# Cross-channel sums of the conv branch's layer norm moved from the vector engine to TensorE accumulation, with gain and bias folded into fewer instructions

A Trainium2 kernel in raw Bass, reviewed for correctness before it was run.

## The reference

~~~python
import math
import jax, jax.numpy as jnp
from jax import lax
import numpy as np
D_MODEL = 1024
BATCH = 1
SEQ = 512
DEPTH = 1
CONV_WIDTH = D_MODEL // 2
CONV_KERNEL = 31
N_HEADS = 8
HEAD_DIM = 64
ATT_WIDTH = N_HEADS * HEAD_DIM
N_BRANCH = 2
D_FF = -(-8 * D_MODEL // (3 * 256)) * 256
IN_COLS = 2 * CONV_WIDTH + 3 * ATT_WIDTH + N_BRANCH * D_MODEL
Q_BLOCK = 128
EPS = 1e-6
def rmsnorm(x, g):
    xf = x.astype(jnp.float32)
    y = xf * lax.rsqrt(jnp.mean(xf * xf, axis=-1, keepdims=True) + EPS)
    return (y * g.astype(jnp.float32)).astype(x.dtype)
def layernorm(x, g, b):
    xf = x.astype(jnp.float32)
    mu = jnp.mean(xf, axis=-1, keepdims=True)
    xc = xf - mu
    y = xc * lax.rsqrt(jnp.mean(xc * xc, axis=-1, keepdims=True) + EPS)
    return (y * g.astype(jnp.float32) + b.astype(jnp.float32)).astype(x.dtype)
def causal_depthwise_conv(u, w, b):
    ch = u.shape[-1]
    y = lax.conv_general_dilated(
        u, w[:, None, :].astype(u.dtype), window_strides=(1,), padding=[(CONV_KERNEL - 1, 0)],
        dimension_numbers=("NWC", "WIO", "NWC"), feature_group_count=ch)
    return y + b
def stick_breaking_attention(q, k, v):
    s_len = q.shape[1]
    scale = 1.0 / math.sqrt(q.shape[-1])
    qf = q.astype(jnp.float32) * scale
    kf = k.astype(jnp.float32)
    vf = v.astype(jnp.float32)
    outs = []
    for start in range(0, s_len, Q_BLOCK):
        end = start + Q_BLOCK
        z = jnp.einsum("bqhd,bkhd->bhqk", qf[:, start:end], kf[:, :end])
        t_idx = start + jnp.arange(Q_BLOCK)[:, None]
        s_idx = jnp.arange(end)[None, :]
        causal = s_idx < t_idx
        log_keep = jnp.where(causal, jax.nn.log_sigmoid(-z), 0.0)
        log_after = lax.cumsum(log_keep, axis=3, reverse=True) - log_keep
        a = jnp.where(causal, jnp.exp(jax.nn.log_sigmoid(z) + log_after), 0.0)
        outs.append(jnp.einsum("bhqk,bkhd->bqhd", a, vf[:, :end]))
    return jnp.concatenate(outs, axis=1).astype(q.dtype)
def hybrid_mixer(h, w_in, conv_w, conv_b, conv_ln_g, conv_ln_b, w_conv_out, w_att_out, w_o):
    b, s, _ = h.shape
    proj = h @ w_in
    glu_in, qkv, gates = jnp.split(proj, [2 * CONV_WIDTH, 2 * CONV_WIDTH + 3 * ATT_WIDTH], axis=-1)
    u_val, u_gate = jnp.split(glu_in, 2, axis=-1)
    u = u_val * jax.nn.sigmoid(u_gate)
    u = causal_depthwise_conv(u, conv_w, conv_b)
    u = jax.nn.silu(layernorm(u, conv_ln_g, conv_ln_b))
    y_conv = u @ w_conv_out
    qkv = qkv.reshape(b, s, 3, N_HEADS, HEAD_DIM)
    o = stick_breaking_attention(qkv[:, :, 0], qkv[:, :, 1], qkv[:, :, 2])
    y_att = o.reshape(b, s, ATT_WIDTH) @ w_att_out
    g_conv, g_att = jnp.split(gates, 2, axis=-1)
    merged = jax.nn.sigmoid(g_conv) * y_conv + jax.nn.sigmoid(g_att) * y_att
    return merged @ w_o
def swiglu_ffn(h, w_ffn_in, w_ffn_out):
    gate, up = jnp.split(h @ w_ffn_in, 2, axis=-1)
    return (jax.nn.silu(gate) * up) @ w_ffn_out
def _normal(k, shape, scale):
    return jax.random.normal(k, shape, jnp.float32) * scale
def first_inputs(seed: int = 0) -> dict:
    key = jax.random.key(seed)
    ks = jax.random.split(key, 20)
    D = D_MODEL
    return {
        "x": _normal(ks[0], (BATCH, SEQ, D), 1.0),
        "c": _normal(ks[1], (BATCH, D), 1.0),
        "ada_w": _normal(ks[2], (DEPTH, D, 6 * D), D ** -0.5),
        "ada_b": _normal(ks[3], (DEPTH, 6 * D), 0.02),
        "pre_mix_g": 1.0 + _normal(ks[4], (DEPTH, D), 0.02),
        "post_mix_g": 1.0 + _normal(ks[5], (DEPTH, D), 0.02),
        "pre_ffn_g": 1.0 + _normal(ks[6], (DEPTH, D), 0.02),
        "post_ffn_g": 1.0 + _normal(ks[7], (DEPTH, D), 0.02),
        "w_in": _normal(ks[8], (DEPTH, D, IN_COLS), D ** -0.5),
        "conv_w": _normal(ks[9], (DEPTH, CONV_KERNEL, CONV_WIDTH), CONV_KERNEL ** -0.5),
        "conv_b": _normal(ks[10], (DEPTH, CONV_WIDTH), 0.02),
        "conv_ln_g": 1.0 + _normal(ks[11], (DEPTH, CONV_WIDTH), 0.02),
        "conv_ln_b": _normal(ks[12], (DEPTH, CONV_WIDTH), 0.02),
        "w_conv_out": _normal(ks[13], (DEPTH, CONV_WIDTH, D), CONV_WIDTH ** -0.5),
        "w_att_out": _normal(ks[14], (DEPTH, ATT_WIDTH, D), ATT_WIDTH ** -0.5),
        "w_o": _normal(ks[15], (DEPTH, D, D), D ** -0.5),
        "w_ffn_in": _normal(ks[16], (DEPTH, D, 2 * D_FF), D ** -0.5),
        "w_ffn_out": _normal(ks[17], (DEPTH, D_FF, D), D_FF ** -0.5),
    }
def first_block(x, c, ada_w, ada_b, pre_mix_g, post_mix_g, pre_ffn_g, post_ffn_g, w_in, conv_w, conv_b,
              conv_ln_g, conv_ln_b, w_conv_out, w_att_out, w_o, w_ffn_in, w_ffn_out):
    c_act = jax.nn.silu(c)
    for l in range(DEPTH):
        mod = c_act @ ada_w[l] + ada_b[l]
        sh1, sc1, ga1, sh2, sc2, ga2 = [m[:, None, :] for m in jnp.split(mod, 6, axis=-1)]
        h = rmsnorm(x, pre_mix_g[l]) * (1.0 + sc1) + sh1
        y = hybrid_mixer(h, w_in[l], conv_w[l], conv_b[l], conv_ln_g[l], conv_ln_b[l],
                         w_conv_out[l], w_att_out[l], w_o[l])
        x = x + ga1 * rmsnorm(y, post_mix_g[l])
        h = rmsnorm(x, pre_ffn_g[l]) * (1.0 + sc2) + sh2
        y = swiglu_ffn(h, w_ffn_in[l], w_ffn_out[l])
        x = x + ga2 * rmsnorm(y, post_ffn_g[l])
    return x
FOX_HEADS = 8
FOX_WIDTH = FOX_HEADS * HEAD_DIM
DIFF_HEADS = 4
DIFF_QK_DIM = 64
DIFF_V_DIM = 2 * DIFF_QK_DIM
DIFF_WIDTH = DIFF_HEADS * DIFF_V_DIM
MIX_WIDTH = FOX_WIDTH + DIFF_WIDTH
D_FF_2 = ((8 * D_MODEL + 767) // 768) * 256
BLOCK_Q = 128
NEG_INF = -1e30
SPLIT_SIZES = (
    FOX_WIDTH,
    FOX_WIDTH,
    FOX_WIDTH,
    FOX_HEADS,
    2 * DIFF_HEADS * DIFF_QK_DIM,
    2 * DIFF_HEADS * DIFF_QK_DIM,
    DIFF_WIDTH,
)
IN_WIDTH = sum(SPLIT_SIZES)
def rms_norm(x, g):
    xf = x.astype(jnp.float32)
    y = xf * lax.rsqrt(jnp.mean(xf * xf, axis=-1, keepdims=True) + EPS)
    return (y * g.astype(jnp.float32)).astype(x.dtype)
def alibi_slopes(n):
    return 2.0 ** (-8.0 * jnp.arange(1, n + 1, dtype=jnp.float32) / n)
def fox_attention(q, k, v, log_f):
    b, h, s_len, d = q.shape
    scale = 1.0 / math.sqrt(d)
    c = jnp.cumsum(log_f, axis=-1)
    pos = jnp.arange(s_len)
    def one_block(i):
        t0 = i * BLOCK_Q
        qb = lax.dynamic_slice_in_dim(q, t0, BLOCK_Q, axis=2)
        cb = lax.dynamic_slice_in_dim(c, t0, BLOCK_Q, axis=2)
        tq = t0 + jnp.arange(BLOCK_Q)
        sc = jnp.einsum('bhqd,bhkd->bhqk', qb, k).astype(jnp.float32) * scale
        sc = sc + (cb[..., :, None] - c[..., None, :])
        sc = jnp.where(pos[None, :] <= tq[:, None], sc, NEG_INF)
        p = jax.nn.softmax(sc, axis=-1)
        return jnp.einsum('bhqk,bhkd->bhqd', p.astype(v.dtype), v)
    out = lax.map(one_block, jnp.arange(s_len // BLOCK_Q))
    return jnp.transpose(out, (1, 2, 0, 3, 4)).reshape(b, h, s_len, d)
def diff_attention(q, k, v, lam, slopes):
    b, h, _, s_len, d = q.shape
    dv = v.shape[-1]
    scale = 1.0 / math.sqrt(d)
    pos = jnp.arange(s_len)
    def one_block(i):
        t0 = i * BLOCK_Q
        qb = lax.dynamic_slice_in_dim(q, t0, BLOCK_Q, axis=3)
        tq = t0 + jnp.arange(BLOCK_Q)
        sc = jnp.einsum('bhcqd,bhckd->bhcqk', qb, k).astype(jnp.float32) * scale
        dist = (tq[:, None] - pos[None, :]).astype(jnp.float32)
        sc = sc - slopes[:, None, None, None] * dist
        sc = jnp.where(pos[None, :] <= tq[:, None], sc, NEG_INF)
        p = jax.nn.softmax(sc, axis=-1)
        a = p[:, :, 0] - lam * p[:, :, 1]
        return jnp.einsum('bhqk,bhkd->bhqd', a.astype(v.dtype), v)
    out = lax.map(one_block, jnp.arange(s_len // BLOCK_Q))
    return jnp.transpose(out, (1, 2, 0, 3, 4)).reshape(b, h, s_len, dv)
def second_inputs(seed: int = 0) -> dict:
    key = jax.random.key(seed)
    ks = jax.random.split(key, 16)
    f32 = jnp.float32
    nrm = lambda k, shape, s: jax.random.normal(k, shape, f32) * s
    x = jax.random.normal(ks[0], (BATCH, SEQ, D_MODEL), f32)
    mix_norm_g = 1.0 + nrm(ks[1], (DEPTH, D_MODEL), 0.02)
    w_in = nrm(ks[2], (DEPTH, D_MODEL, IN_WIDTH), D_MODEL ** -0.5)
    b_forget = 3.0 + nrm(ks[3], (DEPTH, FOX_HEADS), 0.5)
    lambda_q1 = nrm(ks[4], (DEPTH, DIFF_QK_DIM), 0.1)
    lambda_k1 = nrm(ks[5], (DEPTH, DIFF_QK_DIM), 0.1)
    lambda_q2 = nrm(ks[6], (DEPTH, DIFF_QK_DIM), 0.1)
    lambda_k2 = nrm(ks[7], (DEPTH, DIFF_QK_DIM), 0.1)
    diff_norm_g = 1.0 + nrm(ks[8], (DEPTH, DIFF_V_DIM), 0.02)
    w_out = nrm(ks[9], (DEPTH, MIX_WIDTH, D_MODEL), MIX_WIDTH ** -0.5)
    ffn_norm_g = 1.0 + nrm(ks[10], (DEPTH, D_MODEL), 0.02)
    w_gate = nrm(ks[11], (DEPTH, D_MODEL, D_FF_2), D_MODEL ** -0.5)
    w_up = nrm(ks[12], (DEPTH, D_MODEL, D_FF_2), D_MODEL ** -0.5)
    w_down = nrm(ks[13], (DEPTH, D_FF_2, D_MODEL), D_FF_2 ** -0.5)
    final_norm_g = 1.0 + nrm(ks[14], (D_MODEL,), 0.02)
    return {"x": x, "mix_norm_g": mix_norm_g, "w_in": w_in, "b_forget": b_forget,
            "lambda_q1": lambda_q1, "lambda_k1": lambda_k1,
            "lambda_q2": lambda_q2, "lambda_k2": lambda_k2,
            "diff_norm_g": diff_norm_g, "w_out": w_out, "ffn_norm_g": ffn_norm_g,
            "w_gate": w_gate, "w_up": w_up, "w_down": w_down,
            "final_norm_g": final_norm_g}
def second_block(x, mix_norm_g, w_in, b_forget, lambda_q1, lambda_k1, lambda_q2,
              lambda_k2, diff_norm_g, w_out, ffn_norm_g, w_gate, w_up, w_down,
              final_norm_g):
    b, s_len, _ = x.shape
    slopes = alibi_slopes(DIFF_HEADS)
    offsets = list(np.cumsum(SPLIT_SIZES)[:-1])
    for l in range(DEPTH):
        h = rms_norm(x, mix_norm_g[l])
        proj = jnp.einsum('bsd,de->bse', h, w_in[l])
        fq, fk, fv, flog, dq, dk, dv = jnp.split(proj, offsets, axis=-1)
        to_heads = lambda t: jnp.transpose(t.reshape(b, s_len, FOX_HEADS, HEAD_DIM), (0, 2, 1, 3))
        log_f = jax.nn.log_sigmoid(flog.astype(jnp.float32) + b_forget[l].astype(jnp.float32))
        log_f = jnp.transpose(log_f, (0, 2, 1))
        fox_out = fox_attention(to_heads(fq), to_heads(fk), to_heads(fv), log_f)
        fox_out = jnp.transpose(fox_out, (0, 2, 1, 3)).reshape(b, s_len, FOX_WIDTH)
        qk_heads = lambda t: jnp.transpose(t.reshape(b, s_len, DIFF_HEADS, 2, DIFF_QK_DIM), (0, 2, 3, 1, 4))
        dv_h = jnp.transpose(dv.reshape(b, s_len, DIFF_HEADS, DIFF_V_DIM), (0, 2, 1, 3))
        lam_init = 0.8 - 0.6 * math.exp(-0.3 * l)
        lam = (jnp.exp(jnp.sum(lambda_q1[l].astype(jnp.float32) * lambda_k1[l].astype(jnp.float32)))
               - jnp.exp(jnp.sum(lambda_q2[l].astype(jnp.float32) * lambda_k2[l].astype(jnp.float32)))
               + lam_init)
        diff_out = diff_attention(qk_heads(dq), qk_heads(dk), dv_h, lam, slopes)
        diff_out = rms_norm(diff_out, diff_norm_g[l]) * (1.0 - lam_init)
        diff_out = jnp.transpose(diff_out, (0, 2, 1, 3)).reshape(b, s_len, DIFF_WIDTH)
        mixed = jnp.concatenate([fox_out, diff_out], axis=-1)
        x = x + jnp.einsum('bse,ed->bsd', mixed, w_out[l])
        h = rms_norm(x, ffn_norm_g[l])
        g = jnp.einsum('bsd,df->bsf', h, w_gate[l])
        u = jnp.einsum('bsd,df->bsf', h, w_up[l])
        x = x + jnp.einsum('bsf,fd->bsd', jax.nn.silu(g) * u, w_down[l])
    return rms_norm(x, final_norm_g)
def setup_inputs(seed=0):
    out = dict(first_inputs(seed))
    for name, value in second_inputs(seed + 1).items():
        if name != "x":
            out[name + "_2"] = value
    return out
def reference(
    x, c, ada_w, ada_b, pre_mix_g, post_mix_g, pre_ffn_g, post_ffn_g, w_in, conv_w, conv_b,
    conv_ln_g, conv_ln_b, w_conv_out, w_att_out, w_o, w_ffn_in, w_ffn_out, mix_norm_g_2, w_in_2,
    b_forget_2, lambda_q1_2, lambda_k1_2, lambda_q2_2, lambda_k2_2, diff_norm_g_2, w_out_2,
    ffn_norm_g_2, w_gate_2, w_up_2, w_down_2, final_norm_g_2,
):
    x = first_block(
        x, c, ada_w, ada_b, pre_mix_g, post_mix_g, pre_ffn_g, post_ffn_g, w_in, conv_w, conv_b,
        conv_ln_g, conv_ln_b, w_conv_out, w_att_out, w_o, w_ffn_in, w_ffn_out,
    )
    return second_block(
        x, mix_norm_g_2, w_in_2, b_forget_2, lambda_q1_2, lambda_k1_2, lambda_q2_2, lambda_k2_2,
        diff_norm_g_2, w_out_2, ffn_norm_g_2, w_gate_2, w_up_2, w_down_2, final_norm_g_2,
    )
_drawn_inputs = setup_inputs
def setup_inputs(seed=0):
    import zlib
    import numpy as np
    out = dict(_drawn_inputs(seed))
    spreads = {}
    factors = {'pre_mix_g': 4.247,
     'post_mix_g': 4.002,
     'pre_ffn_g': 4.256,
     'post_ffn_g': 5.415,
     'conv_b': 4.513,
     'conv_ln_g': 7.31,
     'conv_ln_b': 7.859,
     'mix_norm_g_2': 4.346,
     'lambda_q1_2': 200.0,
     'lambda_k1_2': 4.554,
     'lambda_q2_2': 84.72,
     'lambda_k2_2': 23.272,
     'diff_norm_g_2': 24.225,
     'ffn_norm_g_2': 5.349,
     'final_norm_g_2': 23.182}
    for name, (base, spread) in spreads.items():
        noise = np.random.default_rng([zlib.crc32(name.encode()), seed]).standard_normal(out[name].shape)
        drawn = base * np.exp(spread * noise) if base else spread * noise
        out[name] = __import__('jax').numpy.asarray(drawn.astype(out[name].dtype))
    for name, factor in factors.items():
        out[name] = (out[name] * factor).astype(out[name].dtype)
    return out
~~~

## The kernel before

This version passed the check below.

Parts that the change does not touch are left out, as marked.

~~~python
from contextlib import ExitStack
import concourse.bass as bass
from concourse import mybir
P = 128
D = 1024
SEQ = 512
KT = D // P
NB = SEQ // P
HEADS = 8
HD = 64
CT = 512 // P
TAPS = 31
PAD = TAPS - 1
EARLY_TAPS = 10
FT = 2816 // P
DH = 4
EPS = 1e-6
NEG = -1e30
LAM_INIT = 0.2
SQRT_MAX = 1.8446742e19
MEAN_MAX = 2.65845e36
RING = 4
AHEAD = 2
PANEL = 1024
WIDE = P * NB * (NB + 1) // 2
COLS, NCOLS = {}, 0
for _name, _w in (("ada_b", 48), ("pre_mix_g", KT), ("post_mix_g", KT), ("pre_ffn_g", KT), ("post_ffn_g", KT),
                  ("mix_norm_g_2", KT), ("ffn_norm_g_2", KT), ("final_norm_g_2", KT), ("conv_w", CT * TAPS),
                  ("conv_b", CT), ("conv_ln_g", CT), ("conv_ln_b", CT), ("diff_norm_g_2", 1), ("b_forget_2", 1)):
    COLS[_name] = NCOLS
    NCOLS += _w
STREAM = [("glu", 2, 4, 0), ("qk1", 2, 0, 0), ("v1", 1, 0, 0), ("gates", 4, 0, 0), ("merge", 2, 4, 0),
          ("wo", 2, 4, 0), ("ffn_mod", 2, 4, 0), ("ffn_in1", 9, 0, 0), ("ffn_out1", 5, 0, 2),
          ("qk2", 2, 0, 0), ("flog", 0, 0, 1), ("v2", 1, 0, 0), ("qk3", 2, 0, 0), ("v3", 1, 0, 0),
          ("wout", 2, 0, 0), ("ffn_in2", 11, 0, 0), ("ffn_out2", 5, 0, 2)]
MS_BANK = {1: 7, 2: 7, 3: 7, 4: 0, 5: 7, 6: 7, 7: 0}
FIRST_ADA = 16
BANK = {"glu": 0, "qk1": 4, "v1": 0, "gates": 0, "merge": 4, "wo": 0, "ffn_mod": 0, "ffn_in1": 4, "ffn_out1": 0,
        "flog": 7, "qk2": 0, "v2": 4, "qk3": 0, "v3": 4, "wout": 0, "ffn_in2": 4, "ffn_out2": 0}
class Phase:
    def __init__(self, name, rounds, ada, tail, p0, q0, a0):
        self.name, self.rounds, self.ada, self.tail, self.p0, self.q0, self.a0 = name, rounds, ada, tail, p0, q0, a0
        self.stride = 4 + ada
        self.bank = BANK[name]
        self.p1 = p0 + 4 * rounds + tail
    def q(self, b):
        return self.q0 + (b if b < 4 else self.stride + b - 4)
PH, _p, _q, _a = {}, 0, FIRST_ADA, FIRST_ADA
for _name, _r, _ada, _tail in STREAM:
    PH[_name] = Phase(_name, _r, _ada, _tail, _p, _q, _a)
    _p, _q, _a = _p + 4 * _r + _tail, _q + (4 + _ada) * _r + _tail, _a + _ada * _r
N_PANELS = _p
def build(nc, t):
    f32, f32r, bf16, i32 = mybir.dt.float32, mybir.dt.float32r, mybir.dt.bfloat16, mybir.dt.int32
    ACT, ALU, AX = mybir.ActivationFunctionType, mybir.AluOpType, mybir.AxisListType
    LN_EXP_TABLES = 6
    ctx = ExitStack()
    with ctx:
        top = [(nc.sbuf_base + 31) // 32 * 32]
        def place(name, shape, dt, at=None):
            size = 2 if dt == bf16 else 4
            for s in shape[1:]:
                size *= s
# ... lines 64 to 82 left out
        gain = place("gain", [P, 4, KT], f32)
        ones_d = place("ones_d", [P, P], f32)
        ones_v = place("ones_v", [P, P], f32)
        ident = place("ident", [P, P], f32)
# ... lines 87 to 100 left out
        K = 1024
        A0 = top[0]
        u_pad = place("u_pad", [P, CT, PAD + SEQ], f32, at=A0)
        conv = place("conv", [P, CT, SEQ], f32, at=A0 + 8704)
        qk_hi = place("qk_hi", [P, 8, SEQ], f32r, at=A0 + 17 * K)
        qk_lo = place("qk_lo", [P, 8, SEQ], f32r, at=A0 + 33 * K)
# ... lines 107 to 115 left out
        gates = place("gates", [P, 2 * KT, SEQ], f32, at=A0 + 57 * K)
        cv_hi = place("cv_hi", [P, CT, SEQ], f32r, at=A0 + 25 * K)
        cv_lo = place("cv_lo", [P, CT, SEQ], f32r, at=A0 + 41 * K)
        y_mix = place("y_mix", [P, KT, SEQ], f32, at=A0)
        act_hi = place("act_hi", [P, FT, SEQ], f32r, at=A0)
# ... lines 121 to 137 left out
        ps = ctx.enter_context(nc.psum_tensor("ps", [P, 8, SEQ], f32))
        def sem(name):
            return ctx.enter_context(nc.semaphore(name))
        raw_full = [sem(f"raw_full{i}") for i in range(RING)]
        raw_used = sem("raw_used")
        hi_ready = sem("hi_ready")
        panel_used = sem("panel_used")
        cols_in, c_in, x_in, lam_in, out_done = (sem("cols_in"), sem("c_in"), sem("x_in"), sem("lam_in"),
                                                 sem("out_done"))
        c_act, consts, consts2, tri_ready, sel_ready = (sem("c_act"), sem("consts"), sem("consts2"),
                                                        sem("tri_ready"), sem("sel_ready"))
        act_seq, dve_seq = sem("act_seq"), sem("dve_seq")
        sq_ready, sq_used, ms_ready, ms_eps, rstd_ready = (sem("sq_ready"), sem("sq_used"), sem("ms_ready"),
                                                           sem("ms_eps"), sem("rstd_ready"))
        t_ready, th_ready, h_ready, yt_ready, x_ready = (sem("t_ready"), sem("th_ready"), sem("h_ready"),
                                                     sem("yt_ready"), sem("x_ready"))
        ffn_ins, vs, qks = ["ffn_mod", "ffn_in1", "ffn_in2"], ["v1", "v2", "v3"], ["qk1", "qk2", "qk3"]
        done = {n: sem(f"done_{n}") for n in vs + ["ffn_out1", "ffn_out2"]}
        a1 = {n: sem(f"a1_{n}") for n in ["glu", "gates", "merge", "wo", "ffn_out1"] + qks + vs + ffn_ins}
        a2 = {n: sem(f"a2_{n}") for n in ffn_ins}
        d1 = {n: sem(f"d1_{n}") for n in ["glu", "merge", "v3", "wout", "ffn_out2"] + ffn_ins}
        d2 = {n: sem(f"d2_{n}") for n in ["merge"] + qks + vs + ffn_ins}
        d3 = {n: sem(f"d3_{n}") for n in ["merge", "ffn_out2"]}
        z_done, z_abs, z_exp, sp_part, sp_ready, c_done = (sem("z_done"), sem("z_abs"), sem("z_exp"), sem("sp_part"),
                                                           sem("sp_ready"), sem("c_done"))
        a_exp, a_hi_ready, a_ready, pv_done, o_hi, o_ready = (sem("a_exp"), sem("a_hi_ready"), sem("a_ready"),
                                                              sem("pv_done"), sem("o_hi"), sem("o_ready"))
        tap, conv_done, cv_mean, cv_sub, cv_sq, cv_sum = (sem("tap"), sem("conv_done"), sem("cv_mean"),
                                                          sem("cv_sub"), sem("cv_sq"), sem("cv_sum"))
        cv_var, cv_eps, cv_rstd, cv_aff, cv_hi_s, cv_ready, cv_add = (
            sem("cv_var"), sem("cv_eps"), sem("cv_rstd"), sem("cv_aff"), sem("cv_hi_s"), sem("cv_ready"), sem("cv_add"))
        s_done, s_max, s_exp, p_ready, t_done = (sem("s_done"), sem("s_max"), sem("s_exp"), sem("p_ready"),
                                                 sem("t_done"))
        pt_hi_s, pt_ready, po_done, po_hi, po_ready = (sem("pt_hi_s"), sem("pt_ready"), sem("po_done"), sem("po_hi"),
                                                       sem("po_ready"))
        flog_b, flog_ln, fc_ready = sem("flog_b"), sem("flog_ln"), sem("fc_ready")
        lam_dot, lam_exp, lam_ready = sem("lam_dot"), sem("lam_exp"), sem("lam_ready")
        dn_sq, dn_ms, dn_eps, dn_rstd, dn_o, dn_hi, dn_ready = (
            sem("dn_sq"), sem("dn_ms"), sem("dn_eps"), sem("dn_rstd"), sem("dn_o"), sem("dn_hi"), sem("dn_ready"))
        dn_clamp, inverse, scaled = sem("dn_clamp"), sem("inverse"), sem("scaled")
        def col(name, i=0, n=1):
            return cols[:, COLS[name] + i:COLS[name] + i + n]
        before = {n: RING + ph.p0 for n, ph in PH.items()}
        def late_tile(name, m, n):
            if m % 4 == 3:
                return panel_used, RING + PH[name].p1 - (n // 4 - 1 - m // 4)
            return done[name], m - m // 4 + 1
        def tile(buf, i):
            return buf[:, bass.ds(i, 1), :].rearrange("p a s -> p (a s)")
        def arrived(q):
            return 16 * (q // RING + 1)
        BY_KEY = [(0, 0, 512), (1, 512, 896), (2, 896, 1280)]
        def prob_of(n):
            return prob[n % 2] if n < HEADS else prob[n % 4]
        def weights_of(n):
            return n + 1 if n < HEADS else HEADS + (n - HEADS) // 2 + 1
        KEY_AT = [0, 512, 896, 1152]
        Q_AT = [0, 128, 384, 768]
        Q_BANK = [(0, 0), (0, 128), (1, 0), (2, 0)]
# ... lines 197 to 229 left out
        def _(pool):
            nc.gpsimd.memset(ones_d[:], 1.0 / D).then_inc(consts, 1)
            nc.gpsimd.memset(ones_v[:], 1.0 / P).then_inc(consts, 1)
            nc.gpsimd.memset(ident[:], 0.0).then_inc(consts, 1)
# ... lines 234 to 260 left out
        def _(act):
# ... lines 262 to 289 left out
            def root(n):
                act.wait_ge(ms_eps, n)
                link(nc.scalar.activation(rstd[:], rstd[:], ACT.Ln))
                nc.scalar.activation(rstd[:], rstd[:], ACT.Exp, scale=-0.5).then_inc(rstd_ready, 1)
            def h_halves(n, shift_of=None):
                for k in range(KT):
# ... lines 296 to 303 left out
            act.wait_ge(c_in, 16)
            nc.scalar.activation(c_all[:], c_all[:], ACT.Silu).then_inc(c_act, 1)
            act.wait_ge(x_in, 16)
            for k in range(KT):
# ... lines 308 to 337 left out
            def soft(h):
# ... lines 339 to 345 left out
                link(nc.scalar.activation(sb_e[:], sb_e[:], ACT.Exp, scale=-1.0))
                nc.scalar.activation(sb_e[:], sb_e[:], ACT.Ln, bias=1.0).then_inc(z_exp, 1)
            def weight(h):
                zb = 3 * (h % 2)
# ... lines 350 to 358 left out
            def head_out(h, hi, bank, ready, out):
                rows = slice(HD * (h % 2), HD * (h % 2) + HD)
                act.wait_ge(ready, h + 1)
                nc.scalar.activation(hi[rows, h // 2, :], ps[rows, bank, :], ACT.Copy).then_inc(out, 1)
            soft(0)
            for h in range(HEADS):
                if h + 1 < HEADS:
                    soft(h + 1)
                weight(h)
                if h:
                    head_out(h - 1, qk_hi, 6 + (h - 1) % 2, pv_done, o_hi)
            head_out(HEADS - 1, qk_hi, 7, pv_done, o_hi)
            def gate_step(r, b):
                act.wait_ge(panel_used, r * 4 + b + 1 + before["gates"])
                nc.scalar.activation(tile(gates, r * 4 + b), ps[:, b, :], ACT.Sigmoid).then_inc(a1["gates"], 1)
            rounds(PH["gates"], gate_step)
            tables(LN_EXP_TABLES)
            for c in range(CT):
                act.wait_ge(cv_sub, c + 1)
                if c >= 2:
                    act.wait_ge(cv_sum, c - 1)
                nc.scalar.activation(sq[c % 2][:], conv[:, c, :], ACT.Square).then_inc(cv_sq, 1)
            act.wait_ge(cv_eps, 1)
            link(nc.scalar.activation(rstd[:], rstd[:], ACT.Ln))
            nc.scalar.activation(rstd[:], rstd[:], ACT.Exp, scale=-0.5).then_inc(cv_rstd, 1)
            for c in range(CT):
                act.wait_ge(cv_aff, c + 1)
                link(nc.scalar.activation(conv[:, c, :], conv[:, c, :], ACT.Silu))
                nc.scalar.activation(cv_hi[:, c, :], conv[:, c, :], ACT.Copy).then_inc(cv_hi_s, 1)
            def merge_step(r, b):
                m = r * 4 + b
                act.wait_ge(d1["merge"], m + 1)
                nc.scalar.activation(tile(h_hi, m), t_buf[b % 2][:], ACT.Copy).then_inc(a1["merge"], 1)
            rounds(PH["merge"], merge_step)
            def wo_step(r, b):
                act.wait_ge(panel_used, r * 4 + b + 1 + before["wo"])
                act.wait_ge(sq_used, r * 4 + b + KT - 1)
                nc.scalar.activation(sq[b % 2][:], ps[:, b, :], ACT.Square).then_inc(sq_ready, 1)
                nc.scalar.activation(tile(y_mix, r * 4 + b), ps[:, b, :], ACT.Copy).then_inc(a1["wo"], 1)
            rounds(PH["wo"], wo_step)
            tables(LN_EXP_TABLES)
            root(2)
            for k in range(KT):
                act.wait_ge(x_ready, k + 1)
                square(2 * KT + k, sq[k % 2][:], x[:, k, :])
            root(3)
            h_halves(1, lambda k: mod[:, 24 + k:25 + k])
            def ffn_step(name, i0):
                def step(r, b):
                    i = r * 2 + b // 2
                    if b % 2 == 0:
                        act.wait_ge(panel_used, r * 4 + b + 1 + before[name])
                        act.wait_ge(d1[name], i + 1)
                        nc.scalar.activation(t_buf[b // 2][:], ps[:, BANK[name] + b, :], ACT.Silu)\
                            .then_inc(a1[name], 1)
                    else:
                        act.wait_ge(d1[name], i + 3)
                        nc.scalar.activation(tile(act_hi, i + i0), sq[b // 2][:], ACT.Copy).then_inc(a2[name], 1)
                return step
            rounds(PH["ffn_mod"], ffn_step("ffn_mod", 0))
# ... lines 419 to 424 left out
            for m in range(KT):
                act.wait_ge(*late_tile("ffn_out1", m, KT))
                nc.scalar.activation(y_ffn[:, m, :], ps[:, m, :], ACT.Copy).then_inc(a1["ffn_out1"], 1)
                square(3 * KT + m, sq[m % 2][:], ps[:, m, :])
            tables(LN_EXP_TABLES)
            root(4)
            for k in range(KT):
                act.wait_ge(x_ready, KT + k + 1)
                square(4 * KT + k, sq[k % 2][:], x[:, k, :])
            root(5)
            h_halves(2)
# ... lines 436 to 441 left out
            link(nc.scalar.activation(t_buf[0][:], t_buf[0][:], ACT.Exp, scale=-1.0))
            nc.scalar.activation(t_buf[0][:], t_buf[0][:], ACT.Ln, bias=1.0).then_inc(flog_ln, 1)
            rounds(PH["v2"], None)
            v_tiles("v2", mv_hi)
# ... lines 446 to 473 left out
            def square_head(h):
                act.wait_ge(dn_clamp, h + 1)
                nc.scalar.activation(sq[h % 2][:], t_buf[h % 2][:], ACT.Square).then_inc(dn_sq, 1)
            def root_head(h):
                act.wait_ge(dn_eps, h + 1)
                link(nc.scalar.activation(rstd[:], rstd[:], ACT.Ln))
                nc.scalar.activation(rstd[:], rstd[:], ACT.Exp, scale=-0.5).then_inc(dn_rstd, 1)
            def hi_head(h):
                act.wait_ge(d1["v3"], h + 1)
# ... lines 483 to 504 left out
            def wout_step(r, b):
                act.wait_ge(d1["wout"], r * 4 + b + 1 + 4)
                act.wait_ge(sq_used, r * 4 + b + 5 * KT - 1)
                nc.scalar.activation(sq[b % 2][:], tile(x, r * 4 + b), ACT.Square).then_inc(sq_ready, 1)
            rounds(PH["wout"], wout_step)
            root(6)
# ... lines 511 to 519 left out
        def _(dve):
# ... lines 521 to 550 left out
            def mean_eps(n):
                if n in (2, 6):
                    dve.wait_ge(ms_ready, 1 if n == 2 else 2)
                else:
                    dve.wait_ge(sq_used, KT * n)
                nc.vector.tensor_scalar(rstd[:], ps[:, MS_BANK[n], :], EPS, None, ALU.add).then_inc(ms_eps, 1)
            def normalise(n, n_root, gain_of, shift_of=None):
                def lo(k):
# ... lines 559 to 567 left out
                for k in range(KT):
                    if k >= 2:
                        dve.wait_ge(h_ready, KT * n + k - 1)
                    nc.vector.scalar_tensor_tensor(out=t_buf[k % 2][:], in0=x[:, k, :], scalar=gain_of(k),
                                                   in1=rstd[:], op0=ALU.mult, op1=ALU.mult).then_inc(t_ready, 1)
                    if k:
                        lo(k - 1)
                lo(KT - 1)
            def add_normed(n, y, n_root, gain_of):
# ... lines 577 to 580 left out
                for k in range(KT):
                    if k >= 2:
                        dve.wait_ge(x_ready, KT * n + k - 1)
                    nc.vector.scalar_tensor_tensor(out=t_buf[k % 2][:], in0=y[:, k, :], scalar=gain_of(k),
                                                   in1=rstd[:], op0=ALU.mult, op1=ALU.mult).then_inc(yt_ready, 1)
                    if k:
                        add(k - 1)
# ... lines 588 to 617 left out
            nc.vector.tensor_copy(tri[:], tri_f[:]).then_inc(tri_ready, 1)
            nc.vector.tensor_scalar(negones[:], ones_d[:], -float(D), None, ALU.mult).then_inc(tri_ready, 1)
            def conv_tap(c, j, out):
                src = u_pad[:, bass.ds(c, 1), j:j + SEQ].rearrange("p a s -> p (a s)")
# ... lines 622 to 636 left out
            def early_taps(r, b):
                for n in range(5 * b, 5 * b + 5):
                    c = r * 2 + n % 2
                    if n >= 2:
                        dve.wait_ge(tap, r * (2 * EARLY_TAPS) + n - 1)
                    conv_tap(c, n // 2, tile(conv, c)).then_inc(tap, 1)
            dve.wait_ge(consts, 9)
            dve.wait_ge(d1["glu"], 2 + CT)
            rounds(PH["qk1"], split_step("qk1", qk_hi, qk_lo, lambda r: r * 4, early_taps))
            n_early = 4 * EARLY_TAPS
            def v_tiles(name, hi, lo):
                for tt in range(NB):
# ... lines 649 to 671 left out
                if h + 1 < HEADS:
                    softplus(h + 1)
                dve.wait_ge(a_hi_ready, h + 1)
                if h:
                    dve.wait_ge(pv_done, h)
                nc.vector.tensor_tensor(a_lo[:], sb_a[:], a_hi[:].bitcast(f32), ALU.subtract).then_inc(a_ready, 1)
                if h:
                    head_lo(h - 1, qk_hi, qk_lo, 6 + (h - 1) % 2, o_hi, o_ready)
            head_lo(HEADS - 1, qk_hi, qk_lo, 7, o_hi, o_ready)
            late = list(range(EARLY_TAPS, TAPS))
            late_at = [0, 6, 11, 16, len(late)]
            per_round = len(late) + 1
            def late_taps(r, b):
                for n in range(late_at[b], late_at[b + 1]):
                    j = late[n]
                    if n == 1:
                        dve.wait_ge(tap, r * per_round + n_early)
                        src = u_pad[:, bass.ds(r, 1), j:j + SEQ].rearrange("p a s -> p (a s)")
                        nc.vector.tensor_scalar(t_buf[0][:], src, cols[:, bass.ds(r * TAPS + COLS["conv_w"] + j, 1)],
                                                None, ALU.mult).then_inc(tap, 1)
                        continue
                    dve.wait_ge(tap, r * per_round + n_early + max(n - 1, 0))
                    conv_tap(r, j, t_buf[0][:] if n % 2 else tile(conv, r)).then_inc(tap, 1)
                if b == 3:
                    dve.wait_ge(tap, r * per_round + n_early + len(late))
                    nc.vector.tensor_tensor(tile(conv, r), tile(conv, r), t_buf[0][:], ALU.add).then_inc(tap, 1)
            rounds(PH["gates"], late_taps)
            n_taps = n_early + CT * per_round
            dve.wait_ge(tap, n_taps)
            link(nc.vector.tensor_tensor(acc[:], conv[:, 0, :], conv[:, 1, :], ALU.add))
            link(nc.vector.tensor_tensor(acc[:], acc[:], conv[:, 2, :], ALU.add))
            nc.vector.tensor_tensor(acc[:], acc[:], conv[:, 3, :], ALU.add).then_inc(cv_add, 1)
            dve.wait_ge(cv_mean, 1)
            for c in range(CT):
                nc.vector.scalar_tensor_tensor(out=conv[:, c, :], in0=ps[:, 6, :], scalar=-float(D // 512),
                                               in1=conv[:, c, :], op0=ALU.mult, op1=ALU.add).then_inc(cv_sub, 1)
            for c in range(CT):
                dve.wait_ge(cv_sq, c + 1)
                if c == 0:
                    nc.vector.tensor_copy(acc[:], sq[0][:]).then_inc(cv_sum, 1)
                else:
                    dve.wait_ge(cv_sum, c)
                    nc.vector.tensor_tensor(acc[:], acc[:], sq[c % 2][:], ALU.add).then_inc(cv_sum, 1)
            dve.wait_ge(cv_var, 1)
            nc.vector.tensor_scalar(rstd[:], ps[:, 7, :], float(D // 512), EPS, ALU.mult, ALU.add).then_inc(cv_eps, 1)
            dve.wait_ge(cv_rstd, 1)
            for c in range(CT):
                link(nc.vector.tensor_tensor(conv[:, c, :], conv[:, c, :], rstd[:], ALU.mult))
                nc.vector.tensor_scalar(conv[:, c, :], conv[:, c, :], col("conv_ln_g", c), col("conv_ln_b", c),
                                        ALU.mult, ALU.add).then_inc(cv_aff, 1)
            for c in range(CT):
                dve.wait_ge(cv_hi_s, c + 1)
                nc.vector.tensor_tensor(cv_lo[:, c, :], conv[:, c, :], cv_hi[:, c, :].bitcast(f32),
                                        ALU.subtract).then_inc(cv_ready, 1)
            def merge_step(r, b):
                m = r * 4 + b
                dve.wait_ge(panel_used, m + 1 + before["merge"])
                dve.wait_ge(a1["gates"], 4 + 2 * KT)
                dve.wait_ge(d2["merge"], m + 1)
                nc.vector.tensor_tensor(t_buf[b % 2][:], ps[:, 4 + 2 * (b % 2), :], tile(gates, m), ALU.mult)\
                    .then_inc(d3["merge"], 1)
                nc.vector.tensor_tensor(sq[b % 2][:], ps[:, 5 + 2 * (b % 2), :], tile(gates, m + KT), ALU.mult)\
                    .then_inc(d3["merge"], 1)
                dve.wait_ge(d3["merge"], m * 2 + 6)
                nc.vector.tensor_tensor(t_buf[b % 2][:], t_buf[b % 2][:], sq[b % 2][:], ALU.add)\
                    .then_inc(d1["merge"], 1)
                dve.wait_ge(a1["merge"], m + 1)
                nc.vector.tensor_tensor(tile(h_lo, m), t_buf[b % 2][:], tile(h_hi, m).bitcast(f32), ALU.subtract)\
                    .then_inc(d2["merge"], 1)
            rounds(PH["merge"], merge_step)
            def wo_step(r, b):
                m = r * 4 + b
                dve.wait_ge(sq_ready, m + KT + 1)
                dve.wait_ge(sq_used, m + KT)
                nc.vector.tensor_tensor(acc[:], acc[:], sq[b % 2][:], ALU.add).then_inc(sq_used, 1)
            link(nc.vector.memset(acc[:], 0.0))
            rounds(PH["wo"], wo_step)
            dve.wait_ge(raw_used, RING + PH["ffn_mod"].q0)
            link(nc.vector.tensor_tensor(mod[:, 16:40], mod[:, 16:40], col("ada_b", 16, 24), ALU.add))
            link(nc.vector.tensor_tensor(gain[:, 1, :], mod[:, 16:24], col("post_mix_g", 0, KT), ALU.mult))
            link(nc.vector.scalar_tensor_tensor(out=gain[:, 2, :], in0=mod[:, 32:40], scalar=1.0,
                                                in1=col("pre_ffn_g", 0, KT), op0=ALU.add, op1=ALU.mult))
            mean_eps(2)
            add_normed(0, y_mix, 2, lambda k: gain[:, 1, k:k + 1])
            mean_eps(3)
            normalise(1, 3, lambda k: gain[:, 2, k:k + 1], lambda k: mod[:, 24 + k:25 + k])
            def ffn_step(name, i0):
                def step(r, b):
                    if b % 2:
                        i = r * 2 + b // 2
                        dve.wait_ge(panel_used, r * 4 + b + 1 + before[name])
                        dve.wait_ge(a1[name], i + 1)
                        nc.vector.tensor_tensor(sq[b // 2][:], ps[:, BANK[name] + b, :], t_buf[b // 2][:],
                                                ALU.mult).then_inc(d1[name], 1)
                        dve.wait_ge(a2[name], i + 1)
                        nc.vector.tensor_tensor(tile(act_lo, i + i0), sq[b // 2][:],
                                                tile(act_hi, i + i0).bitcast(f32), ALU.subtract)\
                            .then_inc(d2[name], 1)
# ... lines 770 to 774 left out
            for b in range(ph.tail):
                p, q = ph.p0 + 4 * ph.rounds + b + AHEAD, ph.q0 + 4 * ph.rounds + b + AHEAD
                lo_half(p, p % RING, q % RING)
            link(nc.vector.tensor_tensor(mod[:, 40:48], mod[:, 40:48], col("ada_b", 40, KT), ALU.add))
            link(nc.vector.tensor_tensor(gain[:, 3, :], mod[:, 40:48], col("post_ffn_g", 0, KT), ALU.mult))
            mean_eps(4)
            dve.wait_ge(a1["ffn_out1"], KT)
            add_normed(1, y_ffn, 4, lambda k: gain[:, 3, k:k + 1])
            mean_eps(5)
            normalise(2, 5, lambda k: col("mix_norm_g_2", k))
            dve.wait_ge(lam_in, 16)
            for i in range(2):
# ... lines 787 to 806 left out
            dve.wait_ge(panel_used, 1 + before["flog"])
            nc.vector.tensor_scalar(fc_f[:], ps[:, 7, :], col("b_forget_2"), None, ALU.add).then_inc(flog_b, 1)
            dve.wait_ge(flog_b, 1)
            link(nc.vector.tensor_scalar(t_buf[1][:], fc_f[:], 0.0, None, ALU.min))
# ... lines 811 to 813 left out
            link(nc.vector.tensor_tensor(sq[0][0:32, :], acc[0:32, :], fc_hl[0:32, :].bitcast(f32), ALU.subtract))
            nc.vector.tensor_copy(fc_hl[32:64, :], sq[0][0:32, :]).then_inc(fc_ready, 1)
            nc.vector.tensor_copy(fc_hl[64:96, :], acc[0:32, :]).then_inc(fc_ready, 1)
            nc.vector.tensor_copy(fc_hl[96:128, :], sq[0][0:32, :]).then_inc(fc_ready, 1)
            rounds(PH["v2"], None)
            v_tiles("v2", mv_hi, mv_lo)
            def maxima(n):
# ... lines 821 to 823 left out
                for qb in range(NB):
                    bank, at = Q_BANK[qb]
                    nc.vector.tensor_reduce(stat[:, n % 4, 0, qb:qb + 1], ps[:, bank, at:at + P * (qb + 1)],
                                            AX.X, ALU.max, negate=True).then_inc(s_max, 1)
            def fox_norm(n):
                dve.wait_ge(s_exp, NB * (n + 1))
# ... lines 830 to 891 left out
            def normalise_head(h):
                dve.wait_ge(dn_rstd, h + 1)
                link(nc.vector.tensor_tensor(rstd[:], rstd[:], acc[:], ALU.mult))
                nc.vector.tensor_tensor(o_diff[:, h, :], o_diff[:, h, :], rstd[:], ALU.mult).then_inc(d1["v3"], 1)
            def lo_head(h):
                dve.wait_ge(dn_hi, h + 1)
# ... lines 898 to 921 left out
            def wout_step(r, b):
# ... lines 923 to 926 left out
                dve.wait_ge(sq_used, m + 5 * KT)
                nc.vector.tensor_tensor(acc[:], acc[:], sq[b % 2][:], ALU.add).then_inc(sq_used, 1)
            link(nc.vector.memset(acc[:], 0.0))
            rounds(PH["wout"], wout_step)
# ... lines 931 to 939 left out
            for k in range(KT):
                nc.vector.scalar_tensor_tensor(out=x[:, k, :], in0=x[:, k, :], scalar=col("final_norm_g_2", k),
                                               in1=rstd[:], op0=ALU.mult, op1=ALU.mult).then_inc(d3["ffn_out2"], 1)
        @block.tensor
        def _(pe):
# ... lines 945 to 980 left out
            def sum_over_features(n):
                pe.wait_ge(sq_used, KT * n)
                nc.tensor.matmul(ps[:, MS_BANK[n], :], ones_d[:], acc[:], start=True, stop=True).then_inc(ms_ready, 1)
            def sum_squares(n):
                for k in range(KT):
# ... lines 986 to 1005 left out
            def ffn_out(name, pairs):
                ph = PH[name]
                def step(r, b, last=False):
                    halves_ready(ph, r, b) if not last else pe.wait_ge(raw_used, ph.q0 + 4 * ph.rounds + b + 1 + RING)
                    for m in range(4):
                        for kk in range(2):
# ... lines 1012 to 1034 left out
            tiles("qk1", h, d2["qk1"])
            pe.wait_ge(d1["glu"], 2 + CT)
            v_product("v1")
            pe.wait_ge(d2["qk1"], 4 + 2 * 4)
            pe.wait_ge(d2["v1"], NB)
            pe.wait_ge(tri_ready, 2)
            KEY_BANK = [(0, 0), (1, 0), (2, 0), (2, 2 * P)]
            free = {"skip_group_check": True}
            def rows_of(i):
                return slice(HD * (i % 2), HD * (i % 2) + HD)
            def scores(h):
# ... lines 1046 to 1048 left out
                for kb in range(NB):
# ... lines 1050 to 1053 left out
                    mul(ps[:, bank, at:at + w],
                        (qk_hi[rows, 4 + h // 2, keys], qk_lo[rows, 4 + h // 2, keys]),
                        (qk_hi[rows, h // 2, queries], qk_lo[rows, h // 2, queries]), at == 0, False, **free)
                    ins = nc.tensor.matmul(ps[:, bank, at:at + P], ident_b[:], mask_kq[:], start=False, stop=True, **free)
                ins.then_inc(z_done, 1)
            def suffix_sums(h):
                pe.wait_ge(sp_ready, h + 1)
                for kb in range(NB):
                    c, at = KEY_BANK[kb]
                    bank = 3 * (h % 2) + c
                    for later in range(kb, NB):
                        w = SEQ - P * later
                        out = ps[:, bank, at + P * (later - kb):at + SEQ - P * kb]
                        for half in (sb_hi, sb_lo):
                            ins = nc.tensor.matmul(out, tri[:] if later == kb else negones[:],
                                                   half[:, KEY_AT[later]:KEY_AT[later] + w],
                                                   start=False, stop=True, **free)
                ins.then_inc(c_done, 1)
            def weighted_v(h, v_of, pair, bank, ready):
                for kb in range(NB):
                    w = SEQ - P * kb
                    part = slice(KEY_AT[kb], KEY_AT[kb] + w)
                    ins = mul(ps[:, bank, P * kb:SEQ], v_of(kb), (pair[0][:, part], pair[1][:, part]),
                              kb == 0, kb == NB - 1)
                ins.then_inc(ready, 1)
            def stick_out(h):
                pe.wait_ge(a_ready, h + 1)
                if h >= 2:
                    pe.wait_ge(o_ready, h - 1)
                cols_ = slice(P * (h // 2), P * (h // 2) + P)
                weighted_v(h, lambda kb: (v_hi[:, kb, cols_], v_lo[:, kb, cols_]), (a_hi, a_lo), 6 + h % 2, pv_done)
            scores(0)
            for i in range(HEADS):
                if i + 1 < HEADS:
                    scores(i + 1)
                suffix_sums(i)
                if i:
                    stick_out(i - 1)
            stick_out(HEADS - 1)
            tiles("gates", h, a1["gates"])
            pe.wait_ge(o_ready, HEADS)
            pe.wait_ge(cv_add, 1)
            nc.tensor.matmul(ps[:, 6, :], ones_d[:], acc[:], start=True, stop=True).then_inc(cv_mean, 1)
            pe.wait_ge(cv_sum, CT)
            nc.tensor.matmul(ps[:, 7, :], ones_d[:], acc[:], start=True, stop=True).then_inc(cv_var, 1)
            pe.wait_ge(cv_ready, CT)
            ph = PH["merge"]
            with pe.Fori(0, ph.rounds) as r:
                for b in range(4):
                    halves_ready(ph, r, b)
                    pe.wait_ge(d3["merge"], r * 8 + 2 * b + 2)
                    for k in range(CT):
                        mul(ps[:, 4 + 2 * (b % 2), :], panel(ph, b, P * k), (cv_hi[:, k, :], cv_lo[:, k, :]),
                            k == 0, k == CT - 1)
                    for k in range(CT):
                        ins = mul(ps[:, 5 + 2 * (b % 2), :], panel(ph, b, P * (CT + k)),
                                  (qk_hi[:, k, :], qk_lo[:, k, :]), k == 0, k == CT - 1)
                    ins.then_inc(panel_used, 1)
            tiles("wo", h, a1["wo"], ready=lambda k: (d2["merge"], 2 + k + 1))
            sum_over_features(2)
            sum_squares(3)
            tiles("ffn_mod", h, d1["ffn_mod"], per=2, ready=lambda k: (h_ready, KT + k + 1))
            tiles("ffn_in1", h, d1["ffn_in1"], per=2)
            ffn_out("ffn_out1", "ffn_in1")
            pe.wait_ge(a1["ffn_out1"], 1)
            sum_squares(4)
            sum_squares(5)
            tiles("qk2", h, d2["qk2"], ready=lambda k: (h_ready, 2 * KT + k + 1))
            ph = PH["flog"]
            pe.wait_ge(raw_used, ph.q0 + 1 + RING)
            for k in range(KT):
                ins = mul(ps[:, 7, :], panel(ph, 0, P * k), h(k), k == 0, k == KT - 1)
            ins.then_inc(panel_used, 1)
            v_product("v2", (flog_b, 1))
            def softmax_scores(n, q_tile, k_tile, row_term):
# ... lines 1129 to 1131 left out
                for qb in range(NB):
# ... lines 1133 to 1136 left out
                    mul(out, (m_hi[rows, q_tile, queries], m_lo[rows, q_tile, queries]),
                        (m_hi[rows, k_tile, 0:w], m_lo[rows, k_tile, 0:w]), at == 0, False, **free)
                    nc.tensor.matmul(out, row_term[0][rows, row_term[1], :], row_term[2][rows, 0:w],
                                     start=False, stop=False, **free)
                    ins = nc.tensor.matmul(ps[:, bank, at + P * qb:at + w], ident_b[:], mask_qk[:], start=False,
                                           stop=True, **free)
                ins.then_inc(s_done, 1)
            def transpose_map(n, buf):
# ... lines 1145 to 1147 left out
                for qb in range(NB):
                    for kb in range(qb + 1):
                        c, at = KEY_BANK[kb]
                        at += P * (qb - kb)
                        ins = nc.tensor.transpose(ps[:, 3 + c, at:at + P],
                                                  buf[:, Q_AT[qb] + P * kb:Q_AT[qb] + P * (kb + 1)], ident[:])
                ins.then_inc(t_done, 1)
# ... lines 1155 to 1183 left out
            def mean_square(i):
                pe.wait_ge(dn_sq, i + 1)
                nc.tensor.matmul(ps[:, 6 + i % 2, :], ones_v[:], sq[i % 2][:], start=True, stop=True).then_inc(dn_ms, 1)
            def diff_out(i):
                pe.wait_ge(pt_ready, HEADS + i + 1)
# ... lines 1189 to 1213 left out
def kernel(**inputs):
# ... lines 1215 to 1268 left out
    for name, a in arrays.items():
        feed[f"in_{name}"] = np.ascontiguousarray(a)
        t[name] = nc.dram_tensor(f"in_{name}", feed[f"in_{name}"].shape, mb.dt.from_np(a.dtype),
                                 kind="ExternalInput").ap()
    t["out"] = nc.dram_tensor("out", (P, KT, SEQ), mb.dt.float32, kind="ExternalOutput").ap()
# ... lines 1274 to 1278 left out
~~~

## The change

The layer norm after the depthwise conv needs a sum and a sum of squares over 512 channels held as four 128-partition tiles. Instead of adding the four tiles on the vector engine and reducing once with `ones_d`, TensorE now accumulates four matmuls in PSUM, bank 6 for the mean and bank 7 for the variance, straight from `conv` and `sq`. The normalisation becomes one `scalar_tensor_tensor` for gain and `rstd`, and `conv_ln_b` enters as the bias of the Silu on ScalarE. This takes a chain of dependent vector instructions off the critical path and drops the semaphores `cv_add` and `cv_var`.

~~~diff
--- before.py
+++ after.py
@@ -18,8 +18,9 @@
 NEG = -1e30
 LAM_INIT = 0.2
 SQRT_MAX = 1.8446742e19
 MEAN_MAX = 2.65845e36
+N_TAPS = CT * (TAPS + 1)
 RING = 4
 AHEAD = 2
 PANEL = 1024
 WIDE = P * NB * (NB + 1) // 2
@@ -163,10 +164,10 @@
         a_exp, a_hi_ready, a_ready, pv_done, o_hi, o_ready = (sem("a_exp"), sem("a_hi_ready"), sem("a_ready"),
                                                               sem("pv_done"), sem("o_hi"), sem("o_ready"))
         tap, conv_done, cv_mean, cv_sub, cv_sq, cv_sum = (sem("tap"), sem("conv_done"), sem("cv_mean"),
                                                           sem("cv_sub"), sem("cv_sq"), sem("cv_sum"))
-        cv_var, cv_eps, cv_rstd, cv_aff, cv_hi_s, cv_ready, cv_add = (
-            sem("cv_var"), sem("cv_eps"), sem("cv_rstd"), sem("cv_aff"), sem("cv_hi_s"), sem("cv_ready"), sem("cv_add"))
+        cv_eps, cv_rstd, cv_aff, cv_hi_s, cv_ready = (
+            sem("cv_eps"), sem("cv_rstd"), sem("cv_aff"), sem("cv_hi_s"), sem("cv_ready"))
         s_done, s_max, s_exp, p_ready, t_done = (sem("s_done"), sem("s_max"), sem("s_exp"), sem("p_ready"),
                                                  sem("t_done"))
         pt_hi_s, pt_ready, po_done, po_hi, po_ready = (sem("pt_hi_s"), sem("pt_ready"), sem("po_done"), sem("po_hi"),
                                                        sem("po_ready"))
@@ -382,9 +383,9 @@
             link(nc.scalar.activation(rstd[:], rstd[:], ACT.Ln))
             nc.scalar.activation(rstd[:], rstd[:], ACT.Exp, scale=-0.5).then_inc(cv_rstd, 1)
             for c in range(CT):
                 act.wait_ge(cv_aff, c + 1)
-                link(nc.scalar.activation(conv[:, c, :], conv[:, c, :], ACT.Silu))
+                link(nc.scalar.activation(conv[:, c, :], conv[:, c, :], ACT.Silu, bias=col("conv_ln_b", c)))
                 nc.scalar.activation(cv_hi[:, c, :], conv[:, c, :], ACT.Copy).then_inc(cv_hi_s, 1)
             def merge_step(r, b):
                 m = r * 4 + b
                 act.wait_ge(d1["merge"], m + 1)
@@ -695,31 +696,20 @@
                 if b == 3:
                     dve.wait_ge(tap, r * per_round + n_early + len(late))
                     nc.vector.tensor_tensor(tile(conv, r), tile(conv, r), t_buf[0][:], ALU.add).then_inc(tap, 1)
             rounds(PH["gates"], late_taps)
-            n_taps = n_early + CT * per_round
-            dve.wait_ge(tap, n_taps)
-            link(nc.vector.tensor_tensor(acc[:], conv[:, 0, :], conv[:, 1, :], ALU.add))
-            link(nc.vector.tensor_tensor(acc[:], acc[:], conv[:, 2, :], ALU.add))
-            nc.vector.tensor_tensor(acc[:], acc[:], conv[:, 3, :], ALU.add).then_inc(cv_add, 1)
+            assert N_TAPS == n_early + CT * per_round
+            dve.wait_ge(tap, N_TAPS)
             dve.wait_ge(cv_mean, 1)
             for c in range(CT):
                 nc.vector.scalar_tensor_tensor(out=conv[:, c, :], in0=ps[:, 6, :], scalar=-float(D // 512),
                                                in1=conv[:, c, :], op0=ALU.mult, op1=ALU.add).then_inc(cv_sub, 1)
-            for c in range(CT):
-                dve.wait_ge(cv_sq, c + 1)
-                if c == 0:
-                    nc.vector.tensor_copy(acc[:], sq[0][:]).then_inc(cv_sum, 1)
-                else:
-                    dve.wait_ge(cv_sum, c)
-                    nc.vector.tensor_tensor(acc[:], acc[:], sq[c % 2][:], ALU.add).then_inc(cv_sum, 1)
-            dve.wait_ge(cv_var, 1)
+            dve.wait_ge(cv_sum, CT)
             nc.vector.tensor_scalar(rstd[:], ps[:, 7, :], float(D // 512), EPS, ALU.mult, ALU.add).then_inc(cv_eps, 1)
             dve.wait_ge(cv_rstd, 1)
             for c in range(CT):
-                link(nc.vector.tensor_tensor(conv[:, c, :], conv[:, c, :], rstd[:], ALU.mult))
-                nc.vector.tensor_scalar(conv[:, c, :], conv[:, c, :], col("conv_ln_g", c), col("conv_ln_b", c),
-                                        ALU.mult, ALU.add).then_inc(cv_aff, 1)
+                nc.vector.scalar_tensor_tensor(out=conv[:, c, :], in0=conv[:, c, :], scalar=col("conv_ln_g", c),
+                                               in1=rstd[:], op0=ALU.mult, op1=ALU.mult).then_inc(cv_aff, 1)
             for c in range(CT):
                 dve.wait_ge(cv_hi_s, c + 1)
                 nc.vector.tensor_tensor(cv_lo[:, c, :], conv[:, c, :], cv_hi[:, c, :].bitcast(f32),
                                         ALU.subtract).then_inc(cv_ready, 1)
@@ -1091,12 +1081,16 @@
                     stick_out(i - 1)
             stick_out(HEADS - 1)
             tiles("gates", h, a1["gates"])
             pe.wait_ge(o_ready, HEADS)
-            pe.wait_ge(cv_add, 1)
-            nc.tensor.matmul(ps[:, 6, :], ones_d[:], acc[:], start=True, stop=True).then_inc(cv_mean, 1)
-            pe.wait_ge(cv_sum, CT)
-            nc.tensor.matmul(ps[:, 7, :], ones_d[:], acc[:], start=True, stop=True).then_inc(cv_var, 1)
+            pe.wait_ge(tap, N_TAPS)
+            for k in range(CT):
+                ins = nc.tensor.matmul(ps[:, 6, :], ones_d[:], conv[:, k, :], start=k == 0, stop=k == CT - 1)
+            ins.then_inc(cv_mean, 1)
+            for k in range(CT):
+                pe.wait_ge(cv_sq, k + 1)
+                nc.tensor.matmul(ps[:, 7, :], ones_d[:], sq[k % 2][:], start=k == 0, stop=k == CT - 1)\
+                    .then_inc(cv_sum, 1)
             pe.wait_ge(cv_ready, CT)
             ph = PH["merge"]
             with pe.Fori(0, ph.rounds) as r:
                 for b in range(4):
~~~

## The check

The check is the build for the chip, then a run in the instruction-level simulator with its race detector on. The run must end, and the outputs must be finite and agree with the reference within bounds. The ways it can end:

A. it passes
B. a data race: two accesses to the same memory (SBUF, PSUM or DRAM) that nothing orders, a PSUM bank conflict among them
C. a semaphore race: a wait that different increments can meet, or an increment or clear that is not ordered with a wait and can change what the wait sees
D. deadlock or hang: instructions wait on each other for ever, whether the build finds the cycle, the simulator stops, or the run times out
E. NaN or inf turns up in an output or on the way
F. wrong values: finite, but they differ from the reference by more than the check allows
G. a read of memory that was never written or still holds another tile's data, or an access out of bounds
H. the build refuses the kernel: no space, an operand or instruction that the hardware rules do not allow, or a check of the builder such as low-precision accumulation
I. the chip stops the program with an error

## The review, before the run

**`tap`, now also awaited by TensorE.** Only vector instructions increment it.
- The early part gives 2 rounds × 4 × 5 = 40.
- Each late round gives 21 taps plus the closing add, 22, over 4 rounds, so 88. The total is 128.
- `N_TAPS = CT * (TAPS + 1)` is 4 × 32 = 128, and the assert agrees.
- 128 is the final value, so `pe.wait_ge(tap, N_TAPS)` needs every conv write to have completed, the last add in round 3 included. No other set of increments can meet it.

**`conv`, read by PE and then overwritten in place.** The mean matmuls read `conv[:, k, :]`, and `cv_mean` sits on the fourth. The vector engine overwrites only after `dve.wait_ge(cv_mean, 1)`. Matmuls complete in order, so all four reads are covered.

The next overwrite, gain times `rstd`, follows `cv_sum` = 4 and `cv_rstd`. PE reached `cv_sum` = 4 through `cv_sq` = 4, and ScalarE reached that through `cv_sub` = 4. So the Square reads and the vector engine's own earlier writes are finished, and no `link` is needed there.

**`sq[0]`, `sq[1]`.**
- ScalarE writes tile c after `act.wait_ge(cv_sum, c - 1)` for c ≥ 2. For c = 2 this needs matmul 0, the reader of `sq[0]`; for c = 3 it needs matmul 1. `cv_sum` is now raised once per matmul, so the old wait values still fit.
- The next writer is `merge_step` on the vector engine, which has already waited for `cv_sum` = 4.

**Banks 6 and 7.** Their last users are `head_out` and `head_lo`; `pe.wait_ge(o_ready, HEADS)` still stands before the first new matmul. Gates uses banks 0 to 3. Bank 6 is read after its group closes. Bank 7 is read only after `dve.wait_ge(cv_sum, CT)`, which includes the `stop` matmul. The groups lie in different banks, each with `start` on k = 0 only. Merge writes 4 to 7 after `cv_ready` = 4, later than both reads.

**Deadlock.** The chain is tap 128 → mean matmuls → `cv_sub` → Square 0 and 1 → matmul 0 → Square 2, and so on → `cv_sum` = 4 → `cv_eps` → `cv_rstd` → `cv_aff`. It has no cycle. PE's new first wait is weaker than the old `cv_add`, which itself came after tap 128, so panel streaming gains no new dependence.

**`acc`.** It is no longer written here. Its next use is the full memset before `wo`, so nothing stale is read.

**`cols` on ScalarE.** The bias `col("conv_ln_b", c)` is a new reader of the DMA-loaded constants. ScalarE has just waited on `cv_aff`, raised by a vector instruction that itself reads `cols`, so the load is ordered before it transitively. The kernel already leans on such chains: PE reads the ScalarE-written `cv_hi` behind `cv_ready` alone.

**Shapes, dtypes and operands.** `ones_d` and `conv` are f32 with N = 512, one bank. `mean_square` already feeds `sq` to a matmul against an f32 ones matrix. A [P,1] bias is an ordinary ACTIVATE operand per the Trainium skill (ScalarE: Activation LUTs).

**Numerics.** Each matmul carries 1/1024, and four tiles sum 512 channels. The factors `-float(D // 512)` = −2 and +2 give −mean and variance. `(conv * g) * rstd` followed by Silu of that plus b matches the reference up to rounding. Silu's in-place write is still linked before the Copy into `cv_hi`.

**Removed names.** `cv_add`, `cv_var` and `n_taps` have no remaining visible use. A use in a part left out would stop the build.

**Least trusted place:** the Silu bias read of `cols` on ScalarE, which has no visible wait of its own on `cols_in`. The `cv_aff` chain closes it.

A 91%, B 3%, C 1%, D 1%, E 0.5%, F 2%, G 0.5%, H 1%, I 0%.

Forecast: A.

## The result

The version passed the check.

## Which parts matter

Each of these was run through the same check:

- the change without its part at lines 167 to 168 (from `cv_var, cv_eps, cv_rstd, cv_aff, cv_hi_s, cv_ready, cv_add = (`) of the kernel before: passed the check

## Why

The change moves a reduction from the vector engine to TensorE. That gives `conv` and `sq` a new reader, and two PSUM banks now hold accumulation groups. Five places carry the risk.

**Start of the mean matmuls.** `conv` is finished when `tap` reaches its final value. The early taps give 2 × 4 × 5 = 40. Each of four late rounds gives 21 + 1 = 22, so 88 more, and the total is 128. `N_TAPS = CT * (TAPS + 1)` is 4 × 32 = 128, and `assert N_TAPS == n_early + CT * per_round` ties the two counts. A value one lower would let PE start before the last add into `conv` of channel tile 3 had landed (not run).

**In-place overwrite of `conv`.** `ins.then_inc(cv_mean, 1)` stands on the fourth matmul, and the vector engine subtracts only after `dve.wait_ge(cv_mean, 1)`. By the Trainium skill (TensorE: Matmul & The Clock Gate), matmuls complete in program order, so one increment covers all four reads. On the first matmul instead, it would have released the overwrite while three tiles were still to be read (not run).

**The two `sq` buffers.** ScalarE writes tile 2 after `act.wait_ge(cv_sum, c - 1)`, that is `cv_sum` ≥ 1. `cv_sum` used to count vector instructions (one copy and three additions) and now counts matmuls. Either way its value k + 1 means that `sq[k % 2]` has been read, so the old wait keeps its meaning.

The increment has to stay on every matmul. In code order ScalarE waits for `cv_sum` ≥ 1 before its third Square, which raises `cv_sq` to 3. PE waits for `cv_sq` ≥ 3 before its third matmul. With `cv_sum` raised only on the fourth matmul, ScalarE would wait for PE and PE for ScalarE (not run).

**Banks 6 and 7.** `pe.wait_ge(o_ready, HEADS)` still stands before the new groups, so the attention outputs have been read. Each group has its own bank, with `start=k == 0` and `stop=k == CT - 1`. On a chip, a start flag on every matmul would have left only the last tile's sum (not run). Bank 6 is read after `cv_mean`, and bank 7 after `dve.wait_ge(cv_sum, CT)`. Merge reuses both only after `pe.wait_ge(cv_ready, CT)`.

The same PE order protects memory reuse. `cv_hi` and `cv_lo` begin at `A0 + 25 * K` and `A0 + 41 * K`, over tiles 4 to 7 of `qk_hi` and `qk_lo`. PE reads those key tiles in `scores` before it issues the mean matmuls, and the writers of `cv_hi` and `cv_lo` follow from `cv_mean` and `cv_sum`.

**Numerics.** `ones_d` holds 1/1024 and there are 512 channels, so the factor `float(D // 512)` = 2 still gives the mean and the variance. Gain and `rstd` are both multiplied in before ScalarE adds the offset. Silu therefore sees gain × normalised value + `conv_ln_b`, as in the reference, and the offset is applied once.

**The run with a part left out.** Without the edit at lines 167 to 168 the version also passed. That keeps `cv_add` and `cv_var` declared but unused, so dropping them is tidying and not needed for correctness. No other part was left out in a run, so the passes do not show which of the remaining waits are needed, nor whether the change is faster.

## On a chip

The simulator pass leaves open how long the eight fp32 matmuls and the Silu with a pointer bias take, and whether rounding stays within bounds on silicon. The skill page on ScalarE says that each `[128,1]` pointer operand adds about 93 ns to an ACTIVATE; no chip run of this kernel is shown, so any net gain rests on nothing shown.

## The review in hindsight

The forecast was right. What decided it was counting `tap` to 128, and seeing that `cv_sum`, raised once per matmul, keeps the old meaning of ScalarE's `act.wait_ge(cv_sum, c - 1)`. Placing `cv_mean` on the fourth matmul then closed the in-place overwrite of `conv`.

The review did not work out the placement of `cv_hi` and `cv_lo` over the key tiles of `qk_hi` and `qk_lo`. The removed wait on `cv_var` lay on that chain too. It holds through PE's program order, from `scores` to the mean matmuls, and the `at=` offsets in the printed code show the overlap.

The place it trusted least, the `cols` read behind `cv_aff`, was closed by a sound argument: the vector instruction that raises `cv_aff` reads `cols` itself.

## What to carry to other kernels

When a reduction moves from one engine to another, list the buffers that gain a reader on the new engine, and find for each the wait that holds back its next writer. When a semaphore keeps its name but gets a new producer, check that each value still means the same event for every old waiter. In an accumulation over several matmuls that has its PSUM bank to itself, as here, check that the start flag stands on the first matmul and on no other. A completion increment on the last matmul comes after all the reads, since matmuls complete in program order; where a source buffer is refilled within the group, as `sq` is, check that the earlier reads are signalled too.
